# Earlier late convolution taps for B/C groups 6 and 7, and a one-bank home for the transposed dt rows

A Trainium2 kernel in raw Bass, reviewed for correctness before it was run.

## The reference

~~~python
import math
import jax, jax.numpy as jnp
from jax import lax
import numpy as np
D_MODEL = 2048
BATCH = 1
SEQ = 256
DEPTH = 1
D_INNER_A = 3 * D_MODEL // 2
HEAD_DIM_A = 64
N_HEADS_A = D_INNER_A // HEAD_DIM_A
N_GROUPS_A = 8
HEADS_PER_GROUP = N_HEADS_A // N_GROUPS_A
D_STATE_A = 128
CONV_A = 4
CHUNK = 256
CONV_DIM_A = D_INNER_A + 2 * N_GROUPS_A * D_STATE_A
D_S5 = D_MODEL // 2
S5_GROUP = 16
N_GROUPS_S5 = D_S5 // S5_GROUP
S5_STATE = 64
D_FF = 256 * ((8 * D_MODEL // 3 + 255) // 256)
CONV_FFN = 3
EPS = 1e-6
DT_MIN = 1e-3
DT_MAX = 1e-1
EIG_MAX = -1e-4
IN_COLS = D_INNER_A + CONV_DIM_A + N_HEADS_A + D_S5 + 2 * D_MODEL
kernel_name = "hybrid_ssd_s5_gated_convffn"
def rmsnorm(x, w):
    xf = x.astype(jnp.float32)
    xf = xf * lax.rsqrt(jnp.mean(xf * xf, axis=-1, keepdims=True) + EPS)
    return xf.astype(x.dtype) * w
def causal_dwconv(x, w, b):
    k = w.shape[0]
    y = lax.conv_general_dilated(
        x, w[:, None, :].astype(x.dtype), window_strides=(1,), padding=[(k - 1, 0)],
        dimension_numbers=("NWC", "WIO", "NWC"), feature_group_count=x.shape[-1])
    return y + b
def segsum(a):
    t = a.shape[-1]
    ar = jnp.broadcast_to(a[..., :, None], a.shape + (t,))
    strict = jnp.tril(jnp.ones((t, t), dtype=bool), k=-1)
    cs = jnp.cumsum(jnp.where(strict, ar, 0.0), axis=-2)
    incl = jnp.tril(jnp.ones((t, t), dtype=bool), k=0)
    return jnp.where(incl, cs, -jnp.inf)
def ssd_chunked(xh, da, bm, cm):
    b, seqlen = xh.shape[:2]
    nc = -(-seqlen // CHUNK)
    pad = nc * CHUNK - seqlen
    if pad:
        xh = jnp.pad(xh, ((0, 0), (0, pad), (0, 0), (0, 0), (0, 0)))
        da = jnp.pad(da, ((0, 0), (0, pad), (0, 0), (0, 0)))
        bm = jnp.pad(bm, ((0, 0), (0, pad), (0, 0), (0, 0)))
        cm = jnp.pad(cm, ((0, 0), (0, pad), (0, 0), (0, 0)))
    X = xh.reshape(b, nc, CHUNK, N_GROUPS_A, HEADS_PER_GROUP, HEAD_DIM_A)
    A = da.reshape(b, nc, CHUNK, N_GROUPS_A, HEADS_PER_GROUP).transpose(0, 3, 4, 1, 2)
    Bc = bm.reshape(b, nc, CHUNK, N_GROUPS_A, D_STATE_A)
    Cc = cm.reshape(b, nc, CHUNK, N_GROUPS_A, D_STATE_A)
    a_cs = jnp.cumsum(A, axis=-1)
    decay_in = jnp.exp(segsum(A))
    cb = jnp.einsum("bclgn,bcsgn->bgcls", Cc, Bc)
    y_diag = jnp.einsum("bgcls,bgrcls,bcsgrp->bclgrp", cb, decay_in, X)
    decay_states = jnp.exp(a_cs[..., -1:] - a_cs)
    states = jnp.einsum("bclgn,bgrcl,bclgrp->bcgrpn", Bc, decay_states, X)
    states = jnp.concatenate([jnp.zeros_like(states[:, :1]), states], axis=1)
    chunk_decay = jnp.exp(segsum(jnp.pad(a_cs[..., -1], ((0, 0), (0, 0), (0, 0), (1, 0)))))
    new_states = jnp.einsum("bgrzc,bcgrpn->bzgrpn", chunk_decay, states)
    states = new_states[:, :-1]
    y_off = jnp.einsum("bclgn,bcgrpn,bgrcl->bclgrp", Cc, states, jnp.exp(a_cs))
    y = (y_diag + y_off).reshape(b, nc * CHUNK, N_GROUPS_A, HEADS_PER_GROUP, HEAD_DIM_A)
    return y[:, :seqlen]
def mamba2_mixer(z, xbc, dt_raw, conv_w, conv_b, dt_bias, a_log, d_skip, norm_w, w_proj):
    b, seqlen, _ = z.shape
    f32 = jnp.float32
    xbc = jax.nn.silu(causal_dwconv(xbc, conv_w, conv_b))
    gn = N_GROUPS_A * D_STATE_A
    xs, bm, cm = jnp.split(xbc, [D_INNER_A, D_INNER_A + gn], axis=-1)
    dt = jax.nn.softplus(dt_raw.astype(f32) + dt_bias.astype(f32))
    a = -jnp.exp(a_log.astype(f32))
    dt_g = dt.reshape(b, seqlen, N_GROUPS_A, HEADS_PER_GROUP)
    xh = xs.astype(f32).reshape(b, seqlen, N_GROUPS_A, HEADS_PER_GROUP, HEAD_DIM_A)
    y = ssd_chunked(xh * dt_g[..., None],
                    dt_g * a.reshape(N_GROUPS_A, HEADS_PER_GROUP),
                    bm.astype(f32).reshape(b, seqlen, N_GROUPS_A, D_STATE_A),
                    cm.astype(f32).reshape(b, seqlen, N_GROUPS_A, D_STATE_A))
    y = y + d_skip.astype(f32).reshape(N_GROUPS_A, HEADS_PER_GROUP)[:, :, None] * xh
    y = y.reshape(b, seqlen, D_INNER_A) * jax.nn.silu(z.astype(f32))
    yg = y.reshape(b, seqlen, N_GROUPS_A, D_INNER_A // N_GROUPS_A)
    yg = yg * lax.rsqrt(jnp.mean(yg * yg, axis=-1, keepdims=True) + EPS)
    y = yg.reshape(b, seqlen, D_INNER_A).astype(z.dtype) * norm_w
    return y @ w_proj
def _lin_rec(e1, e2):
    a1, b1 = e1
    a2, b2 = e2
    return a1 * a2, a2 * b1 + b2
def s5_mixer(u, lam_re, lam_im, log_dt, b_re, b_im, c_re, c_im, d_skip, w_glu):
    b, seqlen, _ = u.shape
    f32 = jnp.float32
    ug = u.astype(f32).reshape(b, seqlen, N_GROUPS_S5, S5_GROUP)
    lam = lax.complex(jnp.minimum(lam_re.astype(f32), EIG_MAX), lam_im.astype(f32))
    dt = jnp.exp(log_dt.astype(f32))[:, None]
    lam_bar = jnp.exp(lam * dt)
    bmat = lax.complex(b_re.astype(f32), b_im.astype(f32))
    cmat = lax.complex(c_re.astype(f32), c_im.astype(f32))
    b_bar = ((lam_bar - 1.0) / lam)[..., None] * bmat
    bu = jnp.einsum("gpc,blgc->blgp", b_bar, ug.astype(jnp.complex64))
    a_el = jnp.broadcast_to(lam_bar, bu.shape)
    _, states = lax.associative_scan(_lin_rec, (a_el, bu), axis=1)
    y = jnp.einsum("gcp,blgp->blgc", cmat, states).real + d_skip.astype(f32).reshape(N_GROUPS_S5, S5_GROUP) * ug
    y = jax.nn.gelu(y.reshape(b, seqlen, D_S5)).astype(u.dtype)
    val, gate = jnp.split(y @ w_glu, 2, axis=-1)
    return val * jax.nn.sigmoid(gate)
def conv_glu_ffn(hn, w_up, conv_w, conv_b, w_down):
    up = causal_dwconv(hn @ w_up, conv_w, conv_b)
    gate, val = jnp.split(up, 2, axis=-1)
    return (jax.nn.silu(gate) * val) @ w_down
def setup_inputs(seed: int = 0) -> dict:
    key = jax.random.key(seed)
    ks = jax.random.split(key, 28)
    f32 = jnp.float32
    L = DEPTH
    def nrm(k, shape, scale):
        return jax.random.normal(k, shape, f32) * scale
    log_lo, log_hi = math.log(DT_MIN), math.log(DT_MAX)
    dt0 = jnp.exp(jax.random.uniform(ks[6], (L, N_HEADS_A), f32, log_lo, log_hi))
    dt_bias = dt0 + jnp.log(-jnp.expm1(-dt0))
    lam_im0 = math.pi * jnp.arange(S5_STATE, dtype=f32)
    return {
        "x": nrm(ks[0], (BATCH, SEQ, D_MODEL), 1.0),
        "norm_mix_w": 1.0 + nrm(ks[1], (L, D_MODEL), 0.02),
        "w_in": nrm(ks[2], (L, D_MODEL, IN_COLS), D_MODEL ** -0.5),
        "conv_a_w": nrm(ks[3], (L, CONV_A, CONV_DIM_A), CONV_A ** -0.5),
        "conv_a_b": nrm(ks[4], (L, CONV_DIM_A), 0.01),
        "dt_bias": dt_bias,
        "a_log": jnp.log(jax.random.uniform(ks[7], (L, N_HEADS_A), f32, 1.0, 16.0)),
        "d_a": 1.0 + nrm(ks[8], (L, N_HEADS_A), 0.02),
        "norm_a_w": 1.0 + nrm(ks[9], (L, D_INNER_A), 0.02),
        "w_proj_a": nrm(ks[10], (L, D_INNER_A, D_MODEL), D_INNER_A ** -0.5),
        "s5_lam_re": -0.5 + nrm(ks[11], (L, N_GROUPS_S5, S5_STATE), 0.01),
        "s5_lam_im": lam_im0 + nrm(ks[12], (L, N_GROUPS_S5, S5_STATE), 0.01),
        "s5_log_dt": jax.random.uniform(ks[13], (L, N_GROUPS_S5), f32, log_lo, log_hi),
        "s5_b_re": nrm(ks[14], (L, N_GROUPS_S5, S5_STATE, S5_GROUP), (2 * S5_GROUP) ** -0.5),
        "s5_b_im": nrm(ks[15], (L, N_GROUPS_S5, S5_STATE, S5_GROUP), (2 * S5_GROUP) ** -0.5),
        "s5_c_re": nrm(ks[16], (L, N_GROUPS_S5, S5_GROUP, S5_STATE), S5_STATE ** -0.5),
        "s5_c_im": nrm(ks[17], (L, N_GROUPS_S5, S5_GROUP, S5_STATE), S5_STATE ** -0.5),
        "s5_d": nrm(ks[18], (L, D_S5), 1.0),
        "w_s5_glu": nrm(ks[19], (L, D_S5, 2 * D_MODEL), D_S5 ** -0.5),
        "w_out": nrm(ks[20], (L, D_MODEL, D_MODEL), D_MODEL ** -0.5),
        "norm_ffn_w": 1.0 + nrm(ks[21], (L, D_MODEL), 0.02),
        "w_up": nrm(ks[22], (L, D_MODEL, 2 * D_FF), D_MODEL ** -0.5),
        "conv_ffn_w": nrm(ks[23], (L, CONV_FFN, 2 * D_FF), CONV_FFN ** -0.5),
        "conv_ffn_b": nrm(ks[24], (L, 2 * D_FF), 0.01),
        "w_down": nrm(ks[25], (L, D_FF, D_MODEL), D_FF ** -0.5),
        "norm_final_w": 1.0 + nrm(ks[26], (D_MODEL,), 0.02),
    }
def reference(x, norm_mix_w, w_in, conv_a_w, conv_a_b, dt_bias, a_log, d_a, norm_a_w, w_proj_a,
              s5_lam_re, s5_lam_im, s5_log_dt, s5_b_re, s5_b_im, s5_c_re, s5_c_im, s5_d, w_s5_glu,
              w_out, norm_ffn_w, w_up, conv_ffn_w, conv_ffn_b, w_down, norm_final_w):
    sizes = [D_INNER_A, CONV_DIM_A, N_HEADS_A, D_S5, D_MODEL, D_MODEL]
    splits = [int(s) for s in np.cumsum(sizes)[:-1]]
    h = x
    for i in range(DEPTH):
        hn = rmsnorm(h, norm_mix_w[i])
        z, xbc, dt_raw, u, g_a, g_b = jnp.split(hn @ w_in[i], splits, axis=-1)
        y_a = mamba2_mixer(z, xbc, dt_raw, conv_a_w[i], conv_a_b[i], dt_bias[i], a_log[i], d_a[i],
                           norm_a_w[i], w_proj_a[i])
        y_b = s5_mixer(u, s5_lam_re[i], s5_lam_im[i], s5_log_dt[i], s5_b_re[i], s5_b_im[i],
                       s5_c_re[i], s5_c_im[i], s5_d[i], w_s5_glu[i])
        merged = jax.nn.sigmoid(g_a) * y_a + jax.nn.sigmoid(g_b) * y_b
        h = h + merged @ w_out[i]
        hn = rmsnorm(h, norm_ffn_w[i])
        h = h + conv_glu_ffn(hn, w_up[i], conv_ffn_w[i], conv_ffn_b[i], w_down[i])
    return rmsnorm(h, norm_final_w)
_drawn_inputs = setup_inputs
def setup_inputs(seed=0):
    import zlib
    import numpy as np
    out = dict(_drawn_inputs(seed))
    spreads = {}
    factors = {'norm_mix_w': 3.215,
     'conv_a_b': 7.714,
     'd_a': 64.0,
     'norm_a_w': 5.297,
     's5_lam_re': 64.0,
     's5_lam_im': 28.192,
     's5_log_dt': 29.088,
     's5_b_re': 39.352,
     's5_b_im': 39.904,
     's5_c_re': 40.024,
     's5_c_im': 39.776,
     'norm_ffn_w': 4.092,
     'conv_ffn_b': 8.0,
     'norm_final_w': 8.395}
    for name, (base, spread) in spreads.items():
        noise = np.random.default_rng([zlib.crc32(name.encode()), seed]).standard_normal(out[name].shape)
        drawn = base * np.exp(spread * noise) if base else spread * noise
        out[name] = __import__('jax').numpy.asarray(drawn.astype(out[name].dtype))
    for name, factor in factors.items():
        out[name] = (out[name] * factor).astype(out[name].dtype)
    return out
~~~

## The kernel before

This version passed the check below.

Parts that the change does not touch are left out, as marked.

~~~python
import math
from contextlib import ExitStack
import numpy as np
import concourse.bass as bass
from concourse import mybir
F32, F32R, I32 = mybir.dt.float32, mybir.dt.float32r, mybir.dt.int32
ALU, ACTF = mybir.AluOpType, mybir.ActivationFunctionType
ds = bass.ds
P = 128
L = 256
D_MODEL, D_INNER, D_S5, D_FF = 2048, 3072, 1024, 5632
HEADS, GROUPS = 48, 8
HPG = HEADS // GROUPS
HALF = HPG // 2
TPG = D_INNER // GROUPS // P
DT = 64 + HEADS
EPS, EIG_MAX = 1e-6, -1e-4
KT = D_MODEL // P
S5T = 32
RING = 4
UNIT = 4 * 256
ML = L + P
PHASES = {"u0": (1, 4, 1), "u": (3, 4, 3), "zx": (24, 4, 4), "bc": (8, 4, 4), "gate": (16, 4, 2),
          "proj": (8, 6, 2), "glu": (16, 2, 2), "out": (8, 4, 2), "up": (44, 4, 2), "down": (8, 11, 4)}
TOKEN_MAJOR = ("gate", "proj", "glu", "up")
MIXED = ("out", "down")
UNIT0, GROUP0, CHUNK0, N_UNITS, N_ALL, N_CHUNKS = {}, {}, {}, 0, 0, 0
for _n, (_g, _q, _b) in PHASES.items():
    UNIT0[_n], GROUP0[_n], CHUNK0[_n] = N_UNITS, N_ALL, N_CHUNKS
    N_UNITS += _g * _q
    if _n in TOKEN_MAJOR:
        N_CHUNKS += _g // 2
    elif _n in MIXED:
        N_CHUNKS += 3
        N_ALL += 2
    else:
        N_ALL += _g
PARM = {}
# ... lines 39 to 43 left out
N_PARM = _at
PIECES = [(0, 1), (1, 2)] + [(k, k + 2) for k in range(2, KT, 2)]
N_UP = PHASES["up"][0] // 2
LOG2E, LN2_HI, LN2_LO = 1.4426950408889634, 0.693359375, -2.12194440054690583e-4
MAGIC = 12582912.0
TWO_PI = 6.2831850
# ... lines 50 to 66 left out
def build_program(nc, a, out):
    ctx = ExitStack()
    with ctx:
        base = nc.sbuf_base + -nc.sbuf_base % 64
        room = nc.sbuf_usable_end - base
        K = 1024
# ... lines 73 to 98 left out
        st = [at(f"st{r}", [P, 2, 2, L], F32, int(off * K)) for r, off in enumerate((140, 180.5, 184.5, 188.5))]
        sx = at("sx", [P, 2, L], F32, 199 * K)
        bz = at("bz", [P, 2, P], F32, 144 * K)
        ubs = at("ubs", [P, L], F32, 145 * K)
        cz = at("cz", [P, 4, 2, 32], F32, 146 * K)
        cfold = at("cfold", [P, 2, S5T, 16], F32, 147 * K)
        iota = at("iota", [P, L], F32, 151 * K)
        s5in = at("s5in", [P, 3, S5T], F32, 125 * K)
        craw = at("craw", [P, 2, S5T, 16], F32, 112 * K)
        ctmp = at("ctmp", [P, 2, S5T, 16], F32, 116 * K)
        s5p = at("s5p", [P, 21, S5T], F32, 120 * K)
        s5i = at("s5i", [P, S5T], I32, 123 * K)
        iotai = at("iotai", [P, L], I32, 124 * K)
        xsq = at("xsq", [P, 4, 4, L], F32, 48 * K)
        wdt = at("wdt", [P, KT, 64], F32, 64 * K)
        W = 176 * K
        dec = [at(f"dec{k}", [P, HALF, ML], F32, W + k * 4608) for k in range(2)]
        xblk = [at(f"xblk{g}", [P, 4, 2, TPG, 32], F32, off * K)
                for g, off in enumerate((136, 144, 140, 140, 152, 152, 152, 152))]
        xraw = [at(f"xraw{g}", [P, 4, 2, TPG, 32], F32, off)
                for g, off in enumerate((147 * K, *[W + 9216] * (GROUPS - 1)))]
        xtok = at("xtok", [P, 2, HPG * 64], F32, W + 12288)
        cbm = at("cbm", [P, ML], F32, W + 15360)
        mask = at("mask", [P, ML], F32, W + 16896)
        mask_in = at("mask_in", [P, ML], F32, W + 18432)
        ident = at("ident", [P, P], F32, W + 19968)
        dtt = at("dtt", [P, 2, HEADS], F32, W + 20480)
        dtx, dte, dtd = (at(n, [P, P], F32, 126 * K + k * 512) for k, n in enumerate(("dtx", "dte", "dtd")))
        dtw = at("dtw", [P, 3, P], F32, 152 * K)
        quad = at("quad", [P, 4, 4, 2, 32], F32, 185 * K - 64)
        quad_out = at("quad_out", [P, 4, 2, 4, 32], F32, 112 * K)
        turned_out = at("turned_out", [P, 4, L], F32, 116 * K)
        quad_down = at("quad_down", [P, 4, 2, 4, 32], F32, 96 * K)
        turned_down = at("turned_down", [P, 4, L], F32, 100 * K)
        flat = at("flat", [P, 4, 4, 2, 32], F32, 189 * K - 64)
        cpad4 = at("cpad4", [P, 4, L + 4], F32, 193 * K - 64)
        C = W + 21 * K
        hw = at("hw", [P, 2, L], F32, 189 * K)
        hsum = at("hsum", [P, 2, L], F32, C)
        fsum = at("fsum", [P, 2, 2, L], F32, C)
        tsum = at("tsum", [P, 2, L], F32, C + 2048)
        cpad = at("cpad", [P, 2, L + 4], F32, C + 4096)
        bc6 = at("bc6", [P, 2, L], F32, C + 2048)
        late_bc = {6: bc6, 7: cpad}
        late_count = {7: 7, 6: 8}
        def bc_of(g, t):
            return late_bc[g][:, t, 0:L] if g in late_bc else bc[:, g, t, :]
        def bc_count(g):
            return 12 + late_count.get(g, g + 1)
        def comes_late(name, i, r):
            return name == "bc" and i == 1 and r in (2, 3)
        parm = at("parm", [P, N_PARM], F32, C + 6208)
        rs = at("rs", [P, L], F32, C + 8832)
        sq = at("sq", [P, 2, L], F32, 185 * K)
        sqacc = at("sqacc", [P, 2, L], F32, 187 * K)
        rcol = at("rcol", [P, 2, 1], F32, 184 * K)
        ident_end = at("ident_end", [P, P], F32, 184 * K + 64)
        ones = at("ones", [P, P], F32, C + 9856)
        s5k = at("s5k", [P, 2, S5T], F32, C + 10368)
        dtp = at("dtp", [P, 3], F32, C + 10624)
        scr = nc.dram_tensor("decay_rows", (HEADS, ML), F32).ap()
        merged_at = nc.dram_tensor("merged_blocks", (2, 4, 32, 4, 128), F32).ap()
        tokens_at = nc.dram_tensor("token_blocks", (2, 4, 32, 4, 192), F32).ap()
        blocks_at = nc.dram_tensor("up_blocks", (4, 32, 4, 256), F32).ap()
        psum = ctx.enter_context(nc.psum_tensor("psum", [P, 8, 512], F32))
        BU = [psum[:, 4 + r, :].rearrange("p (k n) -> p k n", k=2) for r in range(4)]
        YS5, YS5_LAST = psum[:, 2, 0:L], psum[:, 5, 0:L]
        CB = psum[:, 6, 0:ML]
        YY = [psum[:, 7, 0:L], psum[:, 7, L:2 * L], psum[:, 4, 0:L]]
        NS, GROUP_NS, WARM = psum[:, 7, 0:L], psum[:, 5, 0:L], psum[:, 6, 0:P]
        DTS = psum[:, 4, 0:L]
        SUM_T, ROOT_T = psum[:, 4:6, 0:1], psum[:, 6, 0:L]
        LAST = psum[:, 7, 0:L]
        DTT = psum[:, 5:7, ML:ML + HEADS]
        def sem(name):
            return ctx.enter_context(nc.semaphore(name))
        x_in, w_in = [[sem(f"{n}{k}") for k in range(4)] for n in ("x_in", "w_in")]
        parm_in, s5_in, h_in, out_done, scr_w = map(sem, ("parm_in", "s5_in", "h_in", "out_done", "scr_w"))
        dec_in = [sem("dec_in0"), sem("dec_in1")]
        hi_ready, lo_ready, unit_used, hsum_ready, sum_ready = map(
            sem, ("hi_ready", "lo_ready", "unit_used", "hsum_ready", "sum_ready"))
        dve_step, act_step, pool_step, const_ready = map(sem, ("dve_step", "act_step", "pool_step", "const_ready"))
        c_in, parm_rest, b0_in, b_in = map(sem, ("c_in", "parm_rest", "b0_in", "b_in"))
        xsq_sum, xwhi_ready, xwlo_ready, hw_ready, hwhi_ready, hwlo_ready = map(
            sem, ("xsq_sum", "xwhi_ready", "xwlo_ready", "hw_ready", "hwhi_ready", "hwlo_ready"))
        xsq_ready, sq_ready, sqacc_ready, ns_ready, rs_ready, v_ready, vhi_ready, vlo_ready = map(
            sem, ("xsq_ready", "sq_ready", "sqacc_ready", "ns_ready", "rs_ready", "v_ready", "vhi_ready", "vlo_ready"))
        dtp_in, dt_in, dt_exp, dt_row, dt_inv = map(
            sem, ("dtp_in", "dt_in", "dt_exp", "dt_row", "dt_inv"))
        wdt_in, wdt_ready, dts_ready, dt_half, dt_sum, dt_scaled = map(
            sem, ("wdt_in", "wdt_ready", "dts_ready", "dt_half", "dt_sum", "dt_scaled"))
        s5_square, s5_inv, s5p_ready, u_ready, iota_ready, angm_ready = map(
            sem, ("s5_square", "s5_inv", "s5p_ready", "u_ready", "iota_ready", "angm_ready"))
        ubs_ready, rot_free, bu_used, modulus_ready, state_ready, state_in = map(
            sem, ("ubs_ready", "rot_free", "bu_used", "modulus_ready", "state_ready", "state_in"))
        th_ready, sincos, bu_ready, ang_ready, tab_ready, x5_ready, y5_ready, cz_ready, y5_out, y5_gelu, y5_hi, y5_lo = map(
            sem, ("th_ready", "sincos", "bu_ready", "ang_ready", "tab_ready", "x5_ready", "y5_ready", "cz_ready",
                  "y5_out", "y5_gelu", "y5_hi", "y5_lo"))
        tap_ready = sem("tap_ready")
        z_done, conv_done, xbc_done, cb_ready, scan_ready, exp_ready, m_ready, y_ready = map(
            sem, ("z_done", "conv_done", "xbc_done", "cb_ready", "scan_ready", "exp_ready",
                  "m_ready", "y_ready"))
        half_hi, half_lo = sem("half_hi"), sem("half_lo")
        x_blocks, x_written, x_read, first_written, first_read, xtok_ready, dtt_ready = map(
            sem, ("x_blocks", "x_written", "x_read", "first_written", "first_read", "xtok_ready", "dtt_ready"))
        ns_free, late_sum, late_h = map(sem, ("ns_free", "late_sum", "late_h"))
        ident_ready, sum_t_ready, root_ready, inv_ready, row_ready = map(
            sem, ("ident_ready", "sum_t_ready", "root_ready", "inv_ready", "row_ready"))
        ysum_ready, yz_ready, ysq_ready, yns_ready, yrs_ready, yv_ready, yhi_ready, ylo_ready = map(
            sem, ("ysum_ready", "yz_ready", "ysq_ready", "yns_ready", "yrs_ready", "yv_ready", "yhi_ready", "ylo_ready"))
        ga_sig, gb_sig, glu_sig, m_sum, m_hi, m_lo, conv2_done, silu2_done, f_sum, f_hi, f_lo = map(
            sem, ("ga_sig", "gb_sig", "glu_sig", "m_sum", "m_hi", "m_lo", "conv2_done", "silu2_done", "f_sum",
                  "f_hi", "f_lo"))
        up_free, up_turned, cpad4_ready = map(sem, ("up_free", "up_turned", "cpad4_ready"))
        up_written, up_read = map(sem, ("up_written", "up_read"))
        out_free, out_turned, out_added, down_free, down_turned, down_added = map(
            sem, ("out_free", "out_turned", "out_added", "down_free", "down_turned", "down_added"))
        gate_free, proj_free, glu_free, m_turned, m_written, m_read = map(
# ... lines 217 to 224 left out
        def sums(g, half):
            b = group_bank(g)
            return psum[:, b:b + 2, half * L:half * L + L]
        def chunk_banks(name, c):
            b = 2 * ((CHUNK0[name] + c) % 2)
            return psum[:, b:b + 2, :]
        def merged(t, c):
            at_c = t % 2 * L
            return gates[:, t // 2 + 4 * c, :, at_c:at_c + L]
        @block.sync
        def _(sp):
# ... lines 236 to 288 left out
            for lo in (0, 64):
                sp.dma_start(dtp[lo:lo + HEADS, 0:2], a["dtp"]).then_inc(dtp_in, 16)
            for name in list(PHASES)[1:]:
                groups, quads, per = PHASES[name]
# ... lines 293 to 370 left out
        def _(pool):
            step = Tally(pool, pool_step)
            G = nc.gpsimd
# ... lines 374 to 383 left out
            def load_decay(g, half):
                rows = scr[ds(g * HPG + half * HALF, HALF), :]
                pool.dma_start(dec[half][:, :, :], rows.rearrange("(o h) n -> o h n", o=1).to_broadcast([P, HALF, ML])
                               ).then_inc(dec_in[half], 16)
            nc.gpsimd.memset(cz[:, :, :, :], 0.0).then_inc(const_ready, 1)
# ... lines 389 to 521 left out
            for k, at_k in ((0, 0), (1, P), (1, L)):
                pool.dma_start(scr[:, at_k:at_k + P], dtw[64 * k:64 * k + HEADS, 0, :]).then_inc(scr_w, 16)
            state_sums(3)
            fill_next(3)
# ... lines 526 to 581 left out
        def _(act):
# ... lines 583 to 684 left out
            def group_silu(name, i, r):
# ... lines 686 to 688 left out
                if name == "zx" and r % 2 == 0:
                    act.wait_ge(sum_ready, i * per + (g0 + r + 1))
                    to = zx[:, ds(i * 4 + r, 2), 0, :]
                    fn(to, to, ACTF.Silu).then_inc(z_done, 1)
                elif name == "zx":
                    act.wait_ge(conv_done, i * 2 + (r // 2 + 1))
                    act.nop(nofuse=True)
                    to = zx[:, ds(i * 4 + (r - 1), 2), 1, :]
                    fn(to, to, ACTF.Silu).then_inc(xbc_done, 1)
                elif not comes_late(name, i, r):
                    act.wait_ge(conv_done, i * per + (12 + r + 1))
                    to = bc[:, ds(i * 4 + r, 1), :, :].rearrange("p o c n -> p (o c) n")
                    fn(to, to, ACTF.Silu).then_inc(xbc_done, 1)
            def late_tap(g):
                act.wait_ge(sum_ready, phase("bc")[4] + g + 1)
                for t in range(2):
                    ins = fn(bc_of(g, t), bc[:, g, t, :], ACTF.Identity,
                             scale=col("conv_a_w", (24 + 2 * g + t) * 4 + 3), bias=col("conv_a_b", 24 + 2 * g + t))
                ins.then_inc(tap_ready, 1)
            def late_silu(g):
                act.wait_ge(conv_done, bc_count(g))
                to = late_bc[g][:, :, 0:L]
# ... lines 711 to 729 left out
                    hi(2)
                    group_silu(*before)
                    hi(3)
            act.wait_ge(u_ready, 1)
            fn(ubs[:, :], ub[:, 0, :], ACTF.Copy).then_inc(ubs_ready, 1)
            act.wait_ge(iota_ready, 1)
            act.wait_ge(th_ready, 1)
            angles(0)
            mixer_turn("zx", 0, 0, ("u", 0, 2))
            with act.Fori(1, 6) as i:
                step.enter(i, 8, 1)
                mixer_turn("zx", i, i, ("zx", i - 1, 3))
                step.leave(6)
            mixer_turn("bc", 0, 6, ("zx", 5, 3))
            mixer_turn("bc", 1, 7, ("bc", 0, 3))
            def group_root(g):
                act.wait_ge(yns_ready, g + 1)
                root(TPG * P, yrs_ready, g + 2, GROUP_NS)
            def group_hi(g):
                act.wait_ge(yv_ready, g + 1)
                fn(y_hl[:, ds(g * TPG, TPG), 0:L], zx[:, ds(g * TPG, TPG), 1, :], ACTF.Copy).then_inc(yhi_ready, 1)
            def gate_turn(i, prev, last=False):
                u0 = UNIT0["gate"] + i * 8
                def hi(j):
                    split_hi(u0 + j + RING)
                def decay(half):
                    act.wait_ge(scan_ready, i * 2 + (half + 1))
                    fn(dec[half][:, :, :], dec[half][:, :, :], ACTF.Exp).then_inc(exp_ready, 1)
                def tokens(g, k):
                    act.wait_ge(x_read if g > 1 else first_read, 16 * (g - 1) if g > 1 else 16 * g + 16)
                    for hd in range(HPG):
                        a = hd % 2 * 2
                        ins = fn(xtok[:, k, 64 * hd:64 * hd + 64].rearrange("p (a i) -> p a i", a=2),
                                 xraw[g][:, a:a + 2, k, hd // 2, :], ACTF.Identity,
                                 scale=dtt[:, k, g * HPG + hd:g * HPG + hd + 1])
                    if k == 1:
                        ins.then_inc(xtok_ready, 1)
                if prev is None:
                    group_hsum("bc", 1, 3)
                    hi(0)
                    act.wait_ge(x5_ready, 32)
                    act.wait_ge(y5_ready, 8)
                    hi(1)
                    hi(2)
                    decay(0)
                    hi(3)
                    hi(4)
                    decay(1)
                    act.wait_ge(dtt_ready, 1)
                    tokens(0, 0)
                    tokens(0, 1)
                else:
                    hi(0)
                    decay(0)
                    hi(1)
                    tokens(i, 0)
                    tokens(i, 1)
                    decay(1)
                    hi(2)
                    hi(3)
                    group_root(prev)
                if prev is not None:
                    hi(4)
                    group_hi(prev)
                else:
                    act.wait_ge(xbc_done, 18)
                    act.wait_ge(z_done, 12)
                hi(5)
                hi(6)
                act.wait_ge(yz_ready, i + 1)
                fn(zx[:, ds(i * TPG, TPG), 0, :], zx[:, ds(i * TPG, TPG), 1, :], ACTF.Square).then_inc(ysq_ready, 1)
                hi(7)
                act.wait_ge(unit_used, u0 + 8)
                if i == GROUPS - 2:
                    act.wait_ge(x_written, 64 * (GROUPS - 2))
                fn(gates[:, i, :, :], chunk_banks("gate", i), ACTF.Copy).then_inc(gate_free, 1)
                if i == 1:
                    late_tap(7)
                    late_tap(6)
                elif i == 4:
                    late_silu(7)
                    late_silu(6)
            for i in range(GROUPS):
                gate_turn(i, i - 1 if i else None, i == GROUPS - 1)
            def proj_turn(c):
                u0 = UNIT0["proj"] + c * 12
                for j in range(12):
                    split_hi(u0 + j + RING)
                    if c == 0 and j == 0:
                        group_root(GROUPS - 1)
                    if c == 0 and j == 2:
                        group_hi(GROUPS - 1)
                    if j == 4:
                        act.wait_ge(gate_free, c + 1)
                        to = gates[:, c, :, :]
                        fn(to, to, ACTF.Sigmoid).then_inc(ga_sig, 1)
                    if c == 0 and j == 6:
                        fn(ub[:, :, :], ub[:, :, :], ACTF.Gelu_apprx_tanh).then_inc(y5_gelu, 1)
                    if c == 0 and j == 8:
                        act.wait_ge(y5_gelu, 1)
                        act.wait_ge(ylo_ready, 8)
                        fn(yb_hl[:, :, 0:L], ub[:, :, :], ACTF.Copy).then_inc(y5_hi, 1)
            for c in range(4):
                proj_turn(c)
            def glu_sigmoid(c):
                act.wait_ge(unit_used, UNIT0["glu"] + 4 * c + 4)
                if c:
                    act.wait_ge(m_sum, c)
                val_gate = chunk_banks("glu", c).rearrange("p t (g v n) -> p t g v n", g=2, v=2)
                fn(tsum[:, :, :].rearrange("p t (g n) -> p t g n", g=2), val_gate[:, :, :, 1, :], ACTF.Sigmoid
                   ).then_inc(glu_sig, 1)
            def merged_hi(c):
                act.wait_ge(m_turned, c + 1)
                fn(act16[:, 2 * c:2 * c + 2, 0:L], turned_m[c % 2][:, :, :], ACTF.Copy).then_inc(m_hi, 1)
            def glu_turn(c):
                u0 = UNIT0["glu"] + c * 4
                to = merged(c, 1)
                act.wait_ge(gate_free, 8)
                fn(to, to, ACTF.Sigmoid).then_inc(gb_sig, 1)
                for j in range(4):
                    split_hi(u0 + j + RING)
                    if c >= 2 and j == 1:
                        merged_hi(c - 2)
                glu_sigmoid(c)
            for c in range(8):
                glu_turn(c)
# ... lines 856 to 859 left out
            QUADRANTS = [(q, j) for q in range(4) for j in range(4)]
# ... lines 861 to 975 left out
        def _(dve):
            step = Tally(dve, dve_step)
            V = nc.vector
# ... lines 979 to 1145 left out
            def s5_out(blk, sums_at):
                dve.wait_ge(y5_ready, blk + 1)
                to = ub[:, ds(blk, 1), :].rearrange("p o n -> p (o n)")
                V.scalar_tensor_tensor(to, to, col("s5_d", blk), sums_at, ALU.mult, ALU.add).then_inc(y5_out, 1)
            def group_sums(name, i, r):
                _, per, quads, u0, g0 = phase(name)
                if name == "u":
                    u_sums(3)
                elif name == "zx" and r % 2 == 0:
                    add_halves(zx[:, ds(i * 4 + r, 2), 0, :], g0 + r, i * per)
                elif comes_late(name, i, r):
                    add_halves(bc[:, i * 4 + r, :, :], g0 + r, i * per)
                else:
                    add_halves(cpad[:, :, 3:3 + L], g0 + r, i * per)
            def group_conv(name, i, r):
# ... lines 1161 to 1174 left out
                else:
                    to = [bc[:, ds(i * 4 + r, 1), t, :].rearrange("p o n -> p (o n)") for t in range(2)]
                    conv_pair(to, i * 8 + (24 + 2 * r), 4, "conv_a_w", "conv_a_b", conv_done, True)
            def late_add(g, k):
                dve.wait_ge(tap_ready, bc_count(g))
                if k < 2:
# ... lines 1181 to 1189 left out
            def cpad_free(name, i, r):
                if name == "bc" and not comes_late(name, i, r):
                    dve.wait_ge(conv_done, i * 4 + (12 + r + 1))
                elif name == "zx" and r % 2:
                    dve.wait_ge(conv_done, i * 2 + (r // 2 + 1))
            def x_turned(g):
                if g == 1:
                    dve.wait_ge(y5_ready, 8)
                elif g == GROUPS - 1:
                    dve.wait_ge(xbc_done, 12)
                if g > 2:
# ... lines 1201 to 1255 left out
                for k in range(TPG):
                    x = zx[:, ds(g * TPG + k, 1), 1, :].rearrange("p o n -> p (o n)")
                    ins = V.scalar_tensor_tensor(x, x, col("norm_a", g * TPG + k), rs[:, :], ALU.mult, ALU.mult)
                ins.then_inc(yv_ready, 1)
            def group_lo(g):
                q = ds(g * TPG, TPG)
                dve.wait_ge(yhi_ready, g + 1)
                V.tensor_tensor(y_hl[:, q, L:2 * L], zx[:, q, 1, :], y_hl[:, q, 0:L],
                                ALU.subtract).then_inc(ylo_ready, 1)
            def gate_turn(i, prev, first_scan=False, next_scan=True):
                u0 = UNIT0["gate"] + i * 8
                def lo(j):
                    split_lo(u0 + j + RING)
                def scan(half, ahead=0):
                    dve.wait_ge(dec_in[half], i * 16 + (16 + 16 * ahead))
                    for k in range(HALF):
                        ins = V.tensor_tensor_scan(dec[half][:, k, :], dec[half][:, k, :], mask[:, :], 0.0,
                                                   ALU.add, ALU.mult)
                    ins.then_inc(scan_ready, 1)
                def blocks(half):
                    dve.wait_ge(exp_ready, i * 2 + (half + 1))
                    V.tensor_tensor(dec[half][:, :, :], dec[half][:, :, :],
                                    cbm[:, :].rearrange("p (o n) -> p o n", o=1).to_broadcast([P, HALF, ML]),
                                    ALU.mult).then_inc(m_ready, 1)
                def mask_cb():
                    dve.wait_ge(cb_ready, i + 1)
                    if prev is None:
                        V.tensor_copy(dtt[:, :, :], DTT).then_inc(dtt_ready, 1)
                    step.done(V.tensor_tensor(cbm[:, :], CB, mask_in[:, :], ALU.mult))
                if prev is None:
                    lo(0)
                    group_sums("bc", 1, 3)
                    s5_out(7, YS5_LAST)
                    scan(0)
                    lo(1)
                    lo(2)
                    x_turned(1)
                    scan(1)
                    lo(3)
                    mask_cb()
                    blocks(0)
                    blocks(1)
                else:
                    if i in (2, 3, 4):
                        late_add(7, 4 - i)
                    lo(0)
                    if first_scan:
                        scan(0)
                    scan(1)
                    if first_scan:
                        lo(1)
                    mask_cb()
                    blocks(0)
                    blocks(1)
                    if not first_scan:
                        lo(1)
                    if i < GROUPS - 1:
                        x_turned(i + 1)
                    if i in (2, 3, 4):
                        late_add(6, 4 - i)
                    lo(2)
                    lo(3)
                    group_norm(prev)
                lo(4)
                if prev is not None:
                    group_lo(prev)
                lo(5)
                if prev is None:
                    dve.wait_ge(xbc_done, 18)
                    dve.wait_ge(z_done, 12)
                dve.wait_ge(y_ready, i * 2 + 2)
                for k in range(TPG):
                    x = zx[:, ds(i * TPG + k, 1), 1, :].rearrange("p o n -> p (o n)")
                    ins = V.scalar_tensor_tensor(x, x, col("d_a", i * TPG + k), YY[k], ALU.mult, ALU.add)
                step.done(ins)
                q = ds(i * TPG, TPG)
                V.tensor_tensor(zx[:, q, 1, :], zx[:, q, 1, :], zx[:, q, 0, :], ALU.mult).then_inc(yz_ready, 1)
                lo(6)
                dve.wait_ge(ysq_ready, i + 1)
                t = [zx[:, ds(i * TPG + k, 1), 0, :].rearrange("p o n -> p (o n)") for k in range(TPG)]
                mul(t[0], t[0], t[1], ALU.add)
                V.tensor_tensor(t[0], t[0], t[2], ALU.add).then_inc(ysum_ready, 1)
                if next_scan:
                    scan(0, 1)
                lo(7)
            for i in range(GROUPS):
                gate_turn(i, i - 1 if i else None, first_scan=i == 1, next_scan=0 < i < GROUPS - 1)
            def proj_turn(c):
                u0 = UNIT0["proj"] + c * 12
                for j in range(12):
                    split_lo(u0 + j + RING)
                    if c == 0 and j == 0:
                        group_norm(GROUPS - 1)
                    if c == 0 and j == 2:
                        group_lo(GROUPS - 1)
                    if c == 0 and j == 9:
                        dve.wait_ge(y5_hi, 1)
                        V.tensor_tensor(yb_hl[:, :, L:2 * L], ub[:, :, :], yb_hl[:, :, 0:L],
                                        ALU.subtract).then_inc(y5_lo, 1)
                dve.wait_ge(unit_used, u0 + 12)
                dve.wait_ge(ga_sig, c + 1)
                V.tensor_tensor(gates[:, c, :, :], chunk_banks("proj", c), gates[:, c, :, :], ALU.mult
                                ).then_inc(proj_free, 1)
            for c in range(4):
# ... lines 1360 to 1558 left out
        def _(pe):
            mm = nc.tensor.matmul
            def unit(name, r, q, act, i=0):
# ... lines 1562 to 1565 left out
                if q == 0 and name == "out":
                    if r == 6:
                        pe.wait_ge(out_free, 2)
                elif q == 0 and name == "down":
                    pe.wait_ge(down_free, r - 4)
                elif q == 0 and g + (i * per if isinstance(i, int) else 0) >= 2:
                    pe.wait_ge(sum_ready, i * per + (g - 1))
                s, b = n % RING, group_bank(g)
                for k in range(4):
# ... lines 1575 to 1583 left out
                    for t in tiles:
                        mm(psum[:, b + t, :], whi[:, s, cols(t)], x, start=first, stop=False)
                    for t in tiles:
                        ins = mm(psum[:, b + t, L:2 * L], wlo[:, s, cols(t)], x[:, 0:L], start=False, stop=last)
                ins.then_inc(unit_used, 1)
            def unit_tokens(name, c, j, act, i=0):
                n = UNIT0[name] + c * (2 * PHASES[name][1]) + j
                pe.wait_ge(lo_ready, i * 16 + (n + 1))
                if j == 0 and name == "up":
# ... lines 1593 to 1597 left out
                    else:
                        pe.wait_ge(up_free, i * 2 + (c - 1))
                elif j == 0 and name == "down":
                    if c < 2:
                        pe.wait_ge(up_free, N_UP - 1 + c)
                    else:
                        pe.wait_ge(down_free, c - 1)
                elif j == 0 and name == "out" and c == 2:
                    pe.wait_ge(out_free, 1)
                elif j == 0:
                    at_c = CHUNK0[name] + c
                    if at_c < 2:
# ... lines 1610 to 1644 left out
            pe.wait_ge(const_ready, 11)
            pe.wait_ge(u_ready, 1)
            def s5_drive(blk, first=False):
                pe.wait_ge(ubs_ready, blk + 1)
                if first:
                    pe.wait_ge(b0_in, 128)
                else:
                    pe.wait_ge(b_in, blk * 128)
                    pe.wait_ge(bu_used, blk * 4)
                for k in range(2):
                    for r in range(4):
                        rows = slice(32 * r, 32 * r + 32)
                        ins = mm(BU[r][:, k, :], bz[rows, k, :], ubs[rows, :], start=True, stop=True)
                ins.then_inc(bu_ready, 1)
            def s5_products(blk, to):
                pe.wait_ge(cz_ready, blk * 2 + 2)
                pe.wait_ge(state_in, blk * 96 + 96)
                pe.wait_ge(state_ready, blk + 1)
                for k in range(2):
                    for r in range(4):
                        ins = mm(to[32 * r:32 * r + 32], cz[:, r, k, :], st[r][:, 0, k, :], start=k == 0, stop=k == 1)
                ins.then_inc(y5_ready, 1)
            def mixer_turn(name, i, blk, prev):
                for r in range(4):
                    for q in range(4):
                        if prev is None and r == 0:
                            pe.wait_ge(vlo_ready, q + 1)
                        if prev is not None and r == 1 and q == 0:
                            pe.wait_ge(y5_out, prev + 1)
                        unit(name, r, q, act16, i)
                        if r == 0 and q == (0 if prev is None else 1):
                            s5_drive(blk, prev is None)
                            if prev is not None:
                                pe.wait_ge(sum_ready, prev * 4 + (GROUP0["zx"] + 4))
                                s5_products(prev, YS5)
            mixer_turn("zx", 0, 0, None)
            with pe.Fori(1, 6) as i:
                mixer_turn("zx", i, i, i - 1)
            with pe.Fori(0, 2) as i:
                mixer_turn("bc", i, i + 6, i + 5)
            def group_squares(g):
                pe.wait_ge(ysum_ready, g + 1)
                if g:
                    pe.wait_ge(ns_free, g + 1)
                ones_sum([zx[:, ds(g * TPG, 1), 0, :].rearrange("p o n -> p (o n)")], GROUP_NS).then_inc(yns_ready, 1)
            def gate_turn(i, prev):
                def heads(half):
                    pe.wait_ge(m_ready, i * 2 + (half + 1))
                    if half == 0:
                        pe.wait_ge(xtok_ready, i + 1)
                    for k in range(HALF):
                        hd = half * HALF + k
                        y = YY[hd // 2][64 * (hd % 2):64 * (hd % 2) + 64]
                        x = slice(64 * hd, 64 * hd + 64)
                        mm(y, xtok[:, 0, x], dec[half][:, k, 0:L], start=True, stop=False)
                        ins = mm(y[:, P:L], xtok[:, 1, x], dec[half][:, k, L:ML], start=False, stop=True)
                    ins.then_inc(y_ready, 1)
                def cb(g):
                    pe.wait_ge(xbc_done, bc_count(g))
                    b, c = bc_of(g, 0), bc_of(g, 1)
                    mm(CB[:, 0:L], b[:, 0:P], c, start=True, stop=True)
                    mm(CB[:, L:ML], b[:, P:L], c[:, P:L], start=True, stop=True).then_inc(cb_ready, 1)
                for j in range(3 if prev is None else 6 if i == 1 else 5):
                    unit_tokens("gate", i, j, act16)
                if prev is None:
                    s5_products(7, YS5_LAST)
                    unit_tokens("gate", i, 3, act16)
                    pe.wait_ge(y5_out, 8)
                    pe.wait_ge(dt_row, 1)
                    for k in range(2):
                        rows = slice(64 * k, 64 * k + HEADS)
                        nc.tensor.transpose(DTT[:, k, :], rs[rows, 0:P], ident[rows, rows])
                    cb(0)
                    for j in range(4, 8):
                        unit_tokens("gate", i, j, act16)
                else:
                    group_squares(prev)
                heads(0)
                heads(1)
                if i < GROUPS - 1:
                    cb(i + 1)
                if prev is not None:
                    for j in range(6 if i == 1 else 5, 8):
                        unit_tokens("gate", i, j, act16)
            for i in range(GROUPS):
                gate_turn(i, i - 1 if i else None)
            for c in range(4):
                for j in range(12):
                    if c == 0:
                        pe.wait_ge(ylo_ready, (2 * j + 1) // TPG + 1)
                    unit_tokens("proj", c, j, y_hl)
                    if c == 0 and j == 0:
                        group_squares(GROUPS - 1)
            pe.wait_ge(y5_lo, 1)
            for c in range(8):
                for j in range(4):
                    unit_tokens("glu", c, j, yb_hl)
            def late_tile(t):
                _, quads, per = PHASES["down"]
                b = group_bank(GROUP0["down"] + 1) + t
                for q in (quads - 2, quads - 1):
                    n = UNIT0["down"] + (2 * per - 1) * quads + q
                    s = n % RING
                    if t == 0:
                        pe.wait_ge(lo_ready, n + 1)
                    for k in range(4):
                        x, w = ff[:, 4 * q + k + KT, :], slice(k * L + t * P, k * L + t * P + P)
                        end = q == quads - 1 and k == 3
                        if t == 0:
                            mm(psum[:, b, :], whi[:, s, w], x, start=False, stop=False)
                        else:
                            mm(psum[:, b, L:2 * L], whi[:, s, w], x[:, L:2 * L], start=False, stop=False)
                        ins = mm(psum[:, b, L:2 * L], wlo[:, s, w], x[:, 0:L], start=False, stop=end)
                ins.then_inc(late_sum, 1)
                if t == 1:
# ... lines 1760 to 1822 left out
def kernel(**inputs):
# ... lines 1824 to 1826 left out
    w_in = v["w_in"][0]
    cut = np.cumsum([0, D_INNER, D_INNER, 1024, 1024, HEADS, D_S5, 2 * D_MODEL])
    z, x, b, c, dt, u, gate = (w_in[:, cut[k]:cut[k + 1]] for k in range(7))
    glu, up = v["w_s5_glu"][0], v["w_up"][0]
# ... lines 1831 to 1855 left out
    aps = {k: nc.dram_tensor(f"in_{k}", m.shape, mybir.dt.from_np(m.dtype), kind="ExternalInput").ap()
           for k, m in a.items()}
    out = nc.dram_tensor("out", (P, KT, L), F32, kind="ExternalOutput").ap()
# ... lines 1859 to 1863 left out
~~~

## The change

The gate phase should stall less. The dt rows are transposed into the unused tail of PSUM bank 6 instead of banks 5 and 6, so the TensorEngine no longer waits for the last S5 output before transposing. That wait moves to the first later write of bank 5. The late taps of groups 6 and 7 start in gate turn 0, group 6 goes first everywhere because it is consumed first, and the two late Silu calls are spread over turns 4 and 5.

~~~diff
--- before.py
+++ after.py
@@ -139,9 +139,9 @@
         tsum = at("tsum", [P, 2, L], F32, C + 2048)
         cpad = at("cpad", [P, 2, L + 4], F32, C + 4096)
         bc6 = at("bc6", [P, 2, L], F32, C + 2048)
         late_bc = {6: bc6, 7: cpad}
-        late_count = {7: 7, 6: 8}
+        late_count = {6: 7, 7: 8}
         def bc_of(g, t):
             return late_bc[g][:, t, 0:L] if g in late_bc else bc[:, g, t, :]
         def bc_count(g):
             return 12 + late_count.get(g, g + 1)
@@ -168,9 +168,9 @@
         NS, GROUP_NS, WARM = psum[:, 7, 0:L], psum[:, 5, 0:L], psum[:, 6, 0:P]
         DTS = psum[:, 4, 0:L]
         SUM_T, ROOT_T = psum[:, 4:6, 0:1], psum[:, 6, 0:L]
         LAST = psum[:, 7, 0:L]
-        DTT = psum[:, 5:7, ML:ML + HEADS]
+        DTT = psum[:, 6, ML:ML + 2 * HEADS].rearrange("p (k h) -> p k h", k=2)
         def sem(name):
             return ctx.enter_context(nc.semaphore(name))
         x_in, w_in = [[sem(f"{n}{k}") for k in range(4)] for n in ("x_in", "w_in")]
         parm_in, s5_in, h_in, out_done, scr_w = map(sem, ("parm_in", "s5_in", "h_in", "out_done", "scr_w"))
@@ -770,8 +770,10 @@
                     act.wait_ge(x5_ready, 32)
                     act.wait_ge(y5_ready, 8)
                     hi(1)
                     hi(2)
+                    late_tap(6)
+                    late_tap(7)
                     decay(0)
                     hi(3)
                     hi(4)
                     decay(1)
@@ -786,8 +788,10 @@
                     tokens(i, 1)
                     decay(1)
                     hi(2)
                     hi(3)
+                    if i in (4, 5):
+                        late_silu(i + 2)
                     group_root(prev)
                 if prev is not None:
                     hi(4)
                     group_hi(prev)
@@ -802,14 +806,8 @@
                 act.wait_ge(unit_used, u0 + 8)
                 if i == GROUPS - 2:
                     act.wait_ge(x_written, 64 * (GROUPS - 2))
                 fn(gates[:, i, :, :], chunk_banks("gate", i), ACTF.Copy).then_inc(gate_free, 1)
-                if i == 1:
-                    late_tap(7)
-                    late_tap(6)
-                elif i == 4:
-                    late_silu(7)
-                    late_silu(6)
             for i in range(GROUPS):
                 gate_turn(i, i - 1 if i else None, i == GROUPS - 1)
             def proj_turn(c):
                 u0 = UNIT0["proj"] + c * 12
@@ -1296,9 +1294,9 @@
                     blocks(0)
                     blocks(1)
                 else:
                     if i in (2, 3, 4):
-                        late_add(7, 4 - i)
+                        late_add(6, 4 - i)
                     lo(0)
                     if first_scan:
                         scan(0)
                     scan(1)
@@ -1311,9 +1309,9 @@
                         lo(1)
                     if i < GROUPS - 1:
                         x_turned(i + 1)
                     if i in (2, 3, 4):
-                        late_add(6, 4 - i)
+                        late_add(7, 4 - i)
                     lo(2)
                     lo(3)
                     group_norm(prev)
                 lo(4)
@@ -1685,8 +1683,10 @@
             def group_squares(g):
                 pe.wait_ge(ysum_ready, g + 1)
                 if g:
                     pe.wait_ge(ns_free, g + 1)
+                else:
+                    pe.wait_ge(y5_out, 8)
                 ones_sum([zx[:, ds(g * TPG, 1), 0, :].rearrange("p o n -> p (o n)")], GROUP_NS).then_inc(yns_ready, 1)
             def gate_turn(i, prev):
                 def heads(half):
                     pe.wait_ge(m_ready, i * 2 + (half + 1))
@@ -1708,9 +1708,8 @@
                     unit_tokens("gate", i, j, act16)
                 if prev is None:
                     s5_products(7, YS5_LAST)
                     unit_tokens("gate", i, 3, act16)
-                    pe.wait_ge(y5_out, 8)
                     pe.wait_ge(dt_row, 1)
                     for k in range(2):
                         rows = slice(64 * k, 64 * k + HEADS)
                         nc.tensor.transpose(DTT[:, k, :], rs[rows, 0:P], ident[rows, rows])
~~~

## The check

The check is the build for the chip, then a run in the instruction-level simulator with its race detector on. The run must end, and the outputs must be finite and agree with the reference within bounds. The ways it can end:

A. it passes
B. a data race: two accesses to the same memory (SBUF, PSUM or DRAM) that nothing orders, a PSUM bank conflict among them
C. a semaphore race: a wait that different increments can meet, or an increment or clear that is not ordered with a wait and can change what the wait sees
D. deadlock or hang: instructions wait on each other for ever, whether the build finds the cycle, the simulator stops, or the run times out
E. NaN or inf turns up in an output or on the way
F. wrong values: finite, but they differ from the reference by more than the check allows
G. a read of memory that was never written or still holds another tile's data, or an access out of bounds
H. the build refuses the kernel: no space, an operand or instruction that the hardware rules do not allow, or a check of the builder such as low-precision accumulation
I. the chip stops the program with an error

## The review, before the run

**Order of the late groups.** Three counters encode it.
- `late_count = {6: 7, 7: 8}` makes `bc_count(6)` 19 and `bc_count(7)` 20.
- `tap_ready`: ScalarE now runs `late_tap(6)` then `late_tap(7)`, giving 19 and 20.
- `conv_done`: stands at 12 + 6 = 18 before the late groups. In turn 4 VectorE finishes `late_add(6, 0)` before `lo(0)` and `late_add(7, 0)` after `x_turned(5)`, giving 19 and 20.
- `xbc_done`: `late_silu(6)` in turn 4 and `late_silu(7)` in turn 5 give 19 and 20. PE calls `cb(6)` in turn 5 and `cb(7)` in turn 6, each after that turn's `heads`.

Each counter appears to have one incrementing engine, so no wait can be met by the wrong increment. The hidden lines of `late_add` after `if k < 2:` are assumed to treat both groups alike.

**cpad (201K), written by `late_tap(7)`.** The last ordinary user is B/C group 5. ScalarE's `group_silu("bc", 1, 1)` waits `conv_done` 18, and the gate turn issues no further `group_silu`, so that wait belongs to the mixer turns. Groups 6 and 7 sum straight into `bc`, so VectorE does not refill `cpad`. Safe.

**bc6 (C + 2048 = 199K), written by `late_tap(6)`.** These are exactly the bytes of `sx` (199K to 201K), the S5 scratch. The tap used to run at the end of turn 1; it now runs in turn 0 after `hi(2)`. ScalarE has by then passed `act.wait_ge(x5_ready, 32)` and `act.wait_ge(y5_ready, 8)`. The eighth `y5_ready` follows `s5_products(7)`, which waited on `state_ready` 8 and `state_in` 768. Any `sx` access that feeds a state is therefore ordered before the tap. The users of `sx` are not shown, so this place deserves the least trust. `hsum` ends at 199K and does not touch it. `tsum` and `fsum` share the bytes but are not used in the gate phase.

**Tap inputs.** `late_tap` waits `sum_ready` at the group's own count. VectorE reaches `group_sums("bc", 1, 3)` right after `lo(0)`, which needs only ScalarE's earlier `hi(0)` and `group_hsum`. No cycle.

**DTT in bank 6.** CB covers columns 0 to 383 and DTT 384 to 479, inside 512, and the `p k h` view matches `dtt`. Each transpose and each CB product is a separate single write group. Per the Trainium skill's PSUM page, starting a group clears written bits over the bank but not data, so the unread neighbour survives. The earlier version already kept half of DTT beside CB this way.

**Old readers of bank 6.** BU[2] of block 7 shares the bank. PE passed the state waits of `s5_products(7)` before the transposes, and `st[2]` depends on the BU[2] reads. VectorE's copy follows `cb_ready`. The next bank 6 write, `cb(1)`, comes after `heads`, which wait on `xtok_ready` (after `dtt_ready`) and `m_ready`.

**The moved `y5_out` wait.** `s5_out(7, YS5_LAST)` reads bank 5. Between the old wait and the new one PE writes bank 6 (transposes, CB), banks 7 and 4 (heads), and gate chunks in banks 0 to 3. The next bank 5 write is `GROUP_NS` in `group_squares(0)`, which now waits `y5_out` 8. Bank 2 (`YS5`) was released by the `y5_out` 7 wait in the last mixer turn. ScalarE's later Gelu of `ub` is still ordered behind `s5_out(7)` through `yns_ready` and `group_root(0)`.

**Deadlock.** In turn 0 the taps need nothing that depends on `decay(0)`. In turn 4 `late_silu(6)` waits for an add at the start of VectorE's same turn. In turn 5 `late_silu(7)` waits for one from the previous turn. `ysum_ready` 1 comes well after `s5_out(7)` in VectorE order.

**Numerics.** Taps, adds and Silu keep their operands and per-group sequence; only timing differs. `rs` is read after `dt_row` and rewritten only after `yns_ready`.

Chances: A 88%, B 6%, C 1%, D 2%, E 0.5%, F 1.5%, G 0.5%, H 0.5%, I 0%.

Forecast: A

## The result

The version failed with a data race.

~~~text
PsumBankConflict: PSUM bank conflict (core 0): PE WRITE(psum) and the earlier PE WRITE(psum) both use PSUM bank 6, partitions 0-31, and nothing orders them: the earlier instruction is PE instruction #2515 and engine PE is only synchronized with PE instructions through #2458. PSUM collision: two Tensor Engine matmuls from different row tiles (stationary operands at SBUF partitions 0 and 64, tiling mode 64x128) write the same PSUM bank quadrant (partitions 0-127 and 0-127) without ordering. The PE array runs different row tiles of one tiling mode concurrently; on trn2 this is NRT error 1004 (PSUM_COLLISION) at 4 or more fp32 columns per matmul and silently wrong sums at 1-2 columns. Order the two with a semaphore wait, or put them on different banks. (neuron-cc's scheduler fences such pairs, in a pass concourse does not run; Tile serializes the accesses to each PSUM bank.)
Prior Instruction I-9183 :  PE Matmult wait:S[dt_row]>=1 out=[dt.float32@psum_set+3456:[[4096, 128], [1, 48]]] in=[dt.float32@ident_115_set:[[128, 48], [1, 48]], dt.float32@rs_135_set:[[256, 48], [1, 128]]] start_tensor_calc=True stop_tensor_calc=True is_transpose=True tile_size=(64, 128) tile_position=(0, 0) 
Current Instruction I-9184 :  PE Matmult out=[dt.float32@psum_set+3504:[[4096, 128], [1, 48]]] in=[dt.float32@ident_115_set+8256:[[128, 48], [1, 48]], dt.float32@rs_135_set+16384:[[256, 48], [1, 128]]] start_tensor_calc=True stop_tensor_calc=True is_transpose=True tile_size=(64, 128) tile_position=(64, 0) 
~~~

## The repair

A later version passed the same check. Against the failing version:

~~~diff
--- before.py
+++ after.py
@@ -163,19 +163,19 @@
         psum = ctx.enter_context(nc.psum_tensor("psum", [P, 8, 512], F32))
         BU = [psum[:, 4 + r, :].rearrange("p (k n) -> p k n", k=2) for r in range(4)]
         YS5, YS5_LAST = psum[:, 2, 0:L], psum[:, 5, 0:L]
         CB = psum[:, 6, 0:ML]
         YY = [psum[:, 7, 0:L], psum[:, 7, L:2 * L], psum[:, 4, 0:L]]
         NS, GROUP_NS, WARM = psum[:, 7, 0:L], psum[:, 5, 0:L], psum[:, 6, 0:P]
         DTS = psum[:, 4, 0:L]
         SUM_T, ROOT_T = psum[:, 4:6, 0:1], psum[:, 6, 0:L]
         LAST = psum[:, 7, 0:L]
-        DTT = psum[:, 6, ML:ML + 2 * HEADS].rearrange("p (k h) -> p k h", k=2)
+        DTT = psum[:, 4:7:2, ML:ML + HEADS]
         def sem(name):
             return ctx.enter_context(nc.semaphore(name))
         x_in, w_in = [[sem(f"{n}{k}") for k in range(4)] for n in ("x_in", "w_in")]
         parm_in, s5_in, h_in, out_done, scr_w = map(sem, ("parm_in", "s5_in", "h_in", "out_done", "scr_w"))
         dec_in = [sem("dec_in0"), sem("dec_in1")]
         hi_ready, lo_ready, unit_used, hsum_ready, sum_ready = map(
             sem, ("hi_ready", "lo_ready", "unit_used", "hsum_ready", "sum_ready"))
         dve_step, act_step, pool_step, const_ready = map(sem, ("dve_step", "act_step", "pool_step", "const_ready"))
         c_in, parm_rest, b0_in, b_in = map(sem, ("c_in", "parm_rest", "b0_in", "b_in"))
~~~

## Why

The fault is the new home of the transposed dt rows, `DTT = psum[:, 6, ML:ML + 2 * HEADS].rearrange("p (k h) -> p k h", k=2)`, together with the unchanged loop that fills it:

`rows = slice(64 * k, 64 * k + HEADS)`
`nc.tensor.transpose(DTT[:, k, :], rs[rows, 0:P], ident[rows, rows])`

The operands of trip k = 0 lie on partitions 0 to 47, those of k = 1 on partitions 64 to 111. Each needs 48 rows of the array, so each gets a tile 64 rows high, one at row 0 and one at row 64. The tool prints `tile_size=(64, 128)` for both, with `tile_position=(0, 0)` and `tile_position=(64, 0)`. Different row tiles of one tiling mode may run at the same time, so PE program order does not separate their PSUM writes.

The addresses identify the pair. A PSUM partition holds 8 × 512 = 4096 fp32 elements. Bank 6 starts at 3072, and ML is 256 + 128 = 384. Trip k = 0 writes from 3072 + 384 = 3456 and trip k = 1 from 3456 + 48 = 3504, the two offsets in the message. Both are in bank 6, and both outputs cover partitions 0 to 127. The input offsets agree: `rs` + 16384 is 64 × 256, and `ident` + 8256 is 64 × 128 + 64.

The only wait nearby, `pe.wait_ge(dt_row, 1)`, stands before the first transpose. Nothing stands between the two, hence the message that PE is synchronized with PE only through #2458 while the earlier transpose is #2515. Disjoint columns do not help, because the conflict is judged by bank and quadrant.

The version before used `psum[:, 5:7, ML:ML + HEADS]`. That put k = 0 in bank 5 and k = 1 in bank 6, so the same unordered pair never shared a bank.

The repair is the single line `DTT = psum[:, 4:7:2, ML:ML + HEADS]`, which puts k = 0 in bank 4 and k = 1 in bank 6. It removes the shared bank, so it is a cure and does not merely silence the checker. Its run passed.

Bank 4 is free there as far as the shown code tells. Its earlier content is `BU[0]`. PE has passed the `state_ready` and `state_in` waits of `s5_products(7, YS5_LAST)` before it transposes; the lines that read `BU[0]` to form those states are not shown. The next writer is `YY[2]` in `heads`, which waits for `xtok_ready`. ScalarE signals that only after `act.wait_ge(dtt_ready, 1)`, so after VectorE has copied DTT out.

By the waits shown, going back to banks 5 and 6 alone would not have fitted the rest of the change. `pe.wait_ge(y5_out, 8)` no longer precedes the transposes, and `s5_out(7, YS5_LAST)` reads bank 5. The `lo_ready` count that gate unit 3 needs was reached before VectorE's gate turn, so it does not order that read either. That variant was not run.

A semaphore wait between the two transposes is the other remedy the message names. It was also not run.

The reordered `late_count`, the moved `late_tap` and `late_silu` calls, the swapped `late_add` calls and the moved `y5_out` wait have no part in this fault. All of them stay in the version that passed.

## On a chip

Probably yes. The Trainium skill's PSUM page reports that two TensorE writes from different row tiles of one tiling mode into one bank and quadrant raise error 1004 at four or more fp32 columns, and these transposes write 48 columns each. The page speaks of TensorE writes in general, and no chip run of this kernel is shown.

## The review in hindsight

The review opened the right paragraph and asked the wrong question there. It wrote "Each transpose and each CB product is a separate single write group" and concluded that "the unread neighbour survives". That settles the written bits and the column ranges. It assumes, without checking, that two writes by the same engine take turns.

The next sentence, "The earlier version already kept half of DTT beside CB this way", held the clue. Only half had been in bank 6; the other half was in bank 5. The earlier version therefore shows nothing about both transposes sharing a bank.

The line `rows = slice(64 * k, 64 * k + HEADS)` gives the two start partitions, 0 and 64, and so two row tiles. `s5_drive` shows the rule being kept elsewhere: its operands start at `32 * r`, and each r writes its own bank through `BU[r]`.

"Old readers of bank 6" looked at other engines' reads and later writes, never at the two transposes against each other. The doubt went to the earlier `late_tap(6)`, which writes `bc6` over the bytes of `sx` and which the passing version leaves where the change placed it. B was given 6%.

## What to carry to other kernels

When PE outputs are packed into fewer PSUM banks, list the start partitions of the stationary operands of every matmul or transpose that now shares a bank. If two of them fall in different row tiles of one tiling mode, write the same bank and quadrant and nothing orders them, give them different banks, for example, after checking the other users of the new bank, or put between them a semaphore wait that covers the earlier one or an explicit drain. PE program order and disjoint columns do not separate such writes, and neither does a correct account of the written bits.
